# A change to a kernel

A Trainium2 kernel in raw Bass. Each change is traced through the code before it is run; then its result is given, and at the end why.

## The inputs

From the reference program:

~~~python
D_MODEL = 1024
BATCH = 1
SEQ = 512
DEPTH = 1
DEC_BATCH = 8
DEC_SEQ = 4
PAST_LEN = 2048
PAGE_SIZE = 128
HEAD_DIM = 64
NSA_HEADS = 8
NSA_KV_HEADS = 2
NSA_REP = NSA_HEADS // NSA_KV_HEADS
CMP_STRIDE = 16
CMP_BLOCK = 2 * CMP_STRIDE
CMP_HIDDEN = 2 * HEAD_DIM
SEL_BLOCK = 64
SEL_TOPN = 16
NSA_WINDOW = 512
NSA_QBLOCK = 64
DIL_HEADS = 4
DIL_CONFIGS = ((128, 1), (512, 4), (2048, 16))
N_DIL = 3
DIL_QBLOCK = 128
ROPE_THETA = 500000.0
ROPE_DIM = HEAD_DIM // 4
N_GROUPS = 4
EXPERTS_PER_GROUP = 8
N_EXPERTS = N_GROUPS * EXPERTS_PER_GROUP
EXPERT_TOPK = 2
EXPERT_FF = 256
MOE_BLOCK = 128
RMS_EPS = 1e-6
NSA_Q_DIM = NSA_HEADS * HEAD_DIM
NSA_KV_DIM = NSA_KV_HEADS * HEAD_DIM
DIL_DIM = DIL_HEADS * HEAD_DIM
SPLIT_POINTS = (NSA_Q_DIM,
                NSA_Q_DIM + 6 * NSA_KV_DIM,
                NSA_Q_DIM + 6 * NSA_KV_DIM + 3 * NSA_HEADS,
                NSA_Q_DIM + 6 * NSA_KV_DIM + 3 * NSA_HEADS + 3 * N_DIL * DIL_DIM)
~~~

The reference program's inputs, by name, type and shape:

~~~text
x_prompt: float32 [1, 512, 1024]
x_sample: float32 [8, 4, 1024]
cache_nsa_paged: float32 [1, 160, 128, 4, 2, 64]
cache_nsa_win: float32 [1, 8, 512, 2, 2, 64]
cache_dil_w128: float32 [1, 8, 128, 2, 4, 64]
cache_dil_w512: float32 [1, 8, 512, 2, 4, 64]
cache_dil_w2048: float32 [1, 8, 2048, 2, 4, 64]
page_table: int32 [8, 16]
norm_mix: float32 [1, 1024]
w_in: float32 [1, 1024, 5656]
cmp_pe_k: float32 [1, 32, 64]
cmp_w1_k: float32 [1, 2048, 128]
cmp_w2_k: float32 [1, 128, 64]
cmp_pe_v: float32 [1, 32, 64]
cmp_w1_v: float32 [1, 2048, 128]
cmp_w2_v: float32 [1, 128, 64]
w_branch_nsa: float32 [1, 512, 1024]
w_branch_dil: float32 [1, 256, 1024]
w_out: float32 [1, 1024, 1024]
norm_ffn: float32 [1, 1024]
router_grp_w: float32 [1, 1024, 4]
router_grp_b: float32 [1, 4]
router_exp_w: float32 [1, 1024, 32]
router_exp_b: float32 [1, 32]
expert_w_up: float32 [1, 32, 1024, 512]
expert_w_down: float32 [1, 32, 256, 1024]
norm_final: float32 [1024]
~~~

## The kernel

This version passes the check below. Parts that the changes do not touch are left out, as marked.

~~~python
import concourse.bass as bass
from concourse import mybir
from contextlib import ExitStack
import numpy as np
F32, I32, BF16 = mybir.dt.float32, mybir.dt.int32, mybir.dt.bfloat16
ALU, ACT, AX = mybir.AluOpType, mybir.ActivationFunctionType, mybir.AxisListType
P = 128
D = 1024
KD = D // P
TP, BS, SS = 512, 8, 4
TS = BS * SS
T = TP + TS
NT = TP // P
ROWS = [P] * NT + [TS]
HD, NH, KVH, REP = 64, 8, 2, 4
DH = 4
PAST, PAGE, NPAGE = 2048, 128, 16
STRIDE, CBLK = 16, 32
# ... lines 19 to 24 left out
C_MRG = C_DIL + 9 * DD
C_KC, C_VC, C_KS, C_VS, C_KW, C_VW = (C_KV + i * KVD for i in range(6))
WCH = C_MRG // 11
WINDOWS = (128, 512, 2048)
HALF = 8
# ... lines 30 to 32 left out
NG, EPG, NE, FF = 4, 8, 32, 256
# ... lines 34 to 63 left out
CREDIT = 1
MERGE_RING = 3
RAW = 3
class Link:
    def __init__(self, eng, sem, base=None):
        self.eng, self.sem, self.base, self.n = eng, sem, base, 0
# ... lines 70 to 78 left out
def upper_part(dve, out, src):
    return dve.tensor_copy(out, src)
def rest_part(dve, out, whole, upper):
    return dve.tensor_tensor(out, whole, upper, ALU.subtract)
def product_of_parts(pe, out, lhsT, rhs, first, last):
    a, b = lhsT, rhs
    pe.matmul(out, a[0], b[0], start=first, stop=False)
    pe.matmul(out, a[0], b[1], start=False, stop=False)
    return pe.matmul(out, a[1], b[0], start=False, stop=last)
def bc(ap, axis, shape):
    return ap.unsqueeze(axis).to_broadcast(shape)
class Program:
# ... lines 91 to 94 left out
    def sb(self, ctx, name, shape, dt=F32):
        return ctx.enter_context(self.nc.sbuf_tensor(name, shape, dt))
# ... lines 97 to 100 left out
    def ps(self, ctx, name, shape):
        return ctx.enter_context(self.nc.psum_tensor(name, shape, F32))
    def sem(self, name):
        self.used.append(self.nc.alloc_semaphore(name=name))
        return self.used[-1]
# ... lines 106 to 115 left out
    def credit(self):
# ... lines 117 to 122 left out
    def norm_and_project(self, rows, gain, s_x, s_gain, hT, hT_rest, hS, w, wu, wr, s_w, beside, tables_loaded):
        nc = self.nc
        w_in = self.i["w_in"][0]
        TURNS = C_MRG // WCH // 2
        QW = WCH // 4
        with ExitStack() as s:
            acc = self.ps(s, "proj_acc", [P, 8, 512])
            s_up = self.lsem("w_in_upper_ready")
            s_sp = self.lsem("w_in_split")
            s_mm = [self.lsem(f"proj_accumulated{u}") for u in range(2)]
            s_act = self.lsem("proj_copied_by_act")
            s_dve = self.lsem("proj_copied_by_dve")
            ms = self.sb(s, "mix_ms", [P, 2 * (NT + 1)])
            squares = rows[:, 2, 2 * D:3 * D]
            s_sq = self.sem("mix_squares_summed")
# ... lines 138 to 153 stand in the diff
                def _(sp):
                    def load(u, k):
                        sp.wait_ge(s_mm[u], (NT + 1) * k + CREDIT)
                        sp.dma_start(w[:, u, :, :], w_in[:, bass.ds((2 * k + u) * WCH, WCH)]
                                     .rearrange("(k p) c -> p k c", p=P)).then_inc(s_w[u], 16)
                    beside["on_sync"](sp)
# ... lines 160 to 167 left out
                def _(pe):
                    def chunk(u, k):
                        pe.wait_ge(s_sp, 2 * k + u + 1 + CREDIT)
# ... lines 171 to 175 left out
                            return
                        tiles_of_chunk(u, k, range(NT + 1))
                    def transposes(t):
# ... lines 179 to 185 stand in the diff
                                ins.then_inc(s_tp, 1)
                    def prompt_products(u, t, n, cs):
                        tok = slice(t * P, (t + 1) * P)
                        for c in cs:
                            ins = product_of_parts(pe, acc[:, n % 8, 0:WCH],
                                                   (hT[:, c, tok], hT_rest[:, c, tok]),
                                                   (wu[:, u, c, :], wr[u](slice(c, c + 1))), c == 0, c == KD - 1)
                        return ins
                    def tiles_of_chunk(u, k, tiles):
                        for t in tiles:
# ... lines 196 to 198 left out
                            if t < NT:
                                prompt_products(u, t, n, range(KD)).then_inc(s_mm[u], 1)
                                continue
                            for c in range(KD):
                                for j in range(4):
                                    ins = pe.matmul(acc[TS * j:TS * (j + 1), n % 8, 0:QW], hS[:, c, :],
                                                    w[:, u, c, j * QW:(j + 1) * QW], start=c == 0, stop=c == KD - 1)
                            ins.then_inc(s_mm[u], 1)
# ... lines 207 to 219 stand in the diff
                        if t + 2 <= NT:
                            transposes(t + 2)
# ... lines 222 to 227 stand in the diff
                        if n % 2 == which:
                            eng.wait_ge(s_mm[u], (NT + 1) * k + t + 1 + CREDIT)
                            if t < NT:
                                copy(rows[:, t, bass.ds((2 * k + u) * WCH, WCH)], acc[:, n % 8, 0:WCH]).then_inc(done, 1)
                                continue
                            for j in range(4):
                                ins = copy(rows[:TS, t, bass.ds((2 * k + u) * WCH + j * QW, QW)],
                                           acc[TS * j:TS * (j + 1), n % 8, 0:QW])
                            ins.then_inc(done, 1)
                @block.scalar
                def _(act):
                    def rms(t):
                        n = ROWS[t]
                        act.wait_ge(s_x[t], 16)
                        if t > 0:
                            act.wait_ge(s_sq, t)
                        act.activation(squares[:n, :], rows[:n, t, 0:D], ACT.Square, accum_out=ms[:n, t:t + 1]).then_inc(s_sq, 1)
                        act.wait_ge(s_sq, t + 1)
                        act.activation(ms[:n, t:t + 1], ms[:n, t:t + 1], ACT.Sqrt, bias=self.eps[:n, :], scale=1.0 / D).then_inc(s_rms, 1)
                    def copy_turned(t):
# ... lines 248 to 254 stand in the diff
                    for t in range(NT + 1):
                        copy_turned(t)
                        if t + 2 <= NT:
                            rms(t + 2)
                    act.wait_ge(beside["s_cast"], 2)
                    with act.Fori(0, TURNS) as i:
                        for u in range(2):
                            copies(act, 0, act.copy, s_act, u, i)
                    copies(act, 0, act.copy, s_act, 0, TURNS)
                @block.gpsimd
                def _(pool):
                    beside["on_pool"](pool)
                    pool.wait_ge(s_mm[1], NT + 1 + CREDIT)
                    self.bias_steps[0](pool)
                @block.vector
                def _(dve):
                    link = Link(dve, s_norm)
                    def norm(t):
                        n = ROWS[t]
                        dve.wait_ge(s_rms, t + 1)
                        inv = ms[:n, NT + 1 + t:NT + 2 + t]
                        link(dve.reciprocal(inv, ms[:n, t:t + 1]))
# ... lines 277 to 284 stand in the diff
                        dve.wait_ge(s_up, 2 * k + u + 1 + CREDIT)
                        for cs in ((slice(0, KD),), (slice(0, NT + 1), slice(NT + 1, KD)))[u]:
                            ins = rest_part(dve, wr[u](cs), w[:, u, cs], wu[:, u, cs])
# ... lines 288 to 296 stand in the diff
                    split_hT(NT)
                    dve.wait_ge(beside["s_cast"], 2)
                    with dve.Fori(0, TURNS) as i:
                        split(1, i)
                        copies(dve, 1, dve.tensor_copy, s_dve, 0, i)
                        split(0, i + 1)
                        copies(dve, 1, dve.tensor_copy, s_dve, 1, i)
                    for m in range(MERGE_RING):
                        self.split_merge_w(dve, m)
                    copies(dve, 1, dve.tensor_copy, s_dve, 0, TURNS)
    def load_merge_w(self, sp, m):
# ... lines 308 to 313 stand in the diff
        upper_part(dve, self.merge_w_upper[:, q], self.merge_w[:, q]).then_inc(self.s_mu, 1)
        dve.wait_ge(self.s_mu, m + 1)
        rest_part(dve, self.merge_w_rest[:, q], self.merge_w[:, q], self.merge_w_upper[:, q]).then_inc(self.s_ms, 1)
    def finish_rows(self, rows, qrot, src, kcT, vc, hT, hT_rest, sg):
        nc = self.nc
        o = self.o
        n = NCH_P
        with ExitStack() as s:
            ra = self.sb(s, "rot_products", [P, 2, 4, 3 * 8 * HALF])
            xT = self.sb(s, "pc_xT", [P, 2, 8, KVH, n])
            hid = self.sb(s, "pc_hidden", [P, 2, KVH, n])
            tp = [self.ps(s, f"pc_tp{j}", [P, 512]) for j in range(2)]
            hp = [self.ps(s, f"pc_hp{j}", [P, 512])[:, 0:KVH * n].rearrange("p (g c) -> p g c", g=KVH) for j in range(2)]
            kp = self.ps(s, "pc_kp", [P, 512])
            s_tp, s_h, s_g = self.sem("pc_transposed"), self.sem("pc_hidden_summed"), self.sem("pc_gelu_done")
            s_xT = [self.sem("pc_k_xT_copied"), self.sem("pc_v_xT_copied")]
            s_kv, s_out = self.sem("pc_compressed"), self.sem("pc_compressed_copied")
            s_qc = self.lsem("q_copied")
            s_gt = self.lsem("gates_ready")
            s_rot = [self.lsem(f"rows_rotated_by_{e}") for e in ("pool", "dve")]
# ... lines 334 to 340 stand in the diff
            HT = T // 2
            _, bias_pe, bias_copied, bias_read = self.bias_steps
            self.credit()
            with nc.Block() as block:
                @block.sync
                def _(sp):
                    def next_merge_w(ms):
# ... lines 348 to 358 stand in the diff
                        sp.dma_start(dst, src).then_inc(self.s_rows_out, 16)
                    for t in range(NT + 1):
                        sp.wait_ge(s_rot[0], 2 * (t + 1) + CREDIT)
                        sp.wait_ge(s_rot[1], t + 1 + CREDIT)
                        if t < NT:
                            tok = slice(t * P, (t + 1) * P)
                            put(o["nsa_rows_prompt"][0, 0, tok].rearrange("t c g d -> t (c g d)"),
                                rows[:, t, C_KC:C_KW])
                            put(o["nsa_win_prompt"][0, 0, tok].rearrange("t c g d -> t (c g d)"),
# ... lines 368 to 374 left out
                        else:
# ... lines 376 to 378 left out
                                rows[:TS, t, C_KW:C_GATE])
                            for g in range(3):
# ... lines 381 to 411 stand in the diff
                            for g in range(KVH):
# ... lines 413 to 423 stand in the diff
                        pe.matmul(kp[:, 0:n - 1], self.w2k[:, g, :], hid[:, 0, g, 0:n - 1], start=g == 0, stop=g == 1)
                    for g in range(KVH):
# ... lines 426 to 432 stand in the diff
                    def merge_sigmoid(m):
                        if m >= 2:
                            act.wait_ge(s_mst[m % 2], 16 * (m // 2))
                        for half in range(2):
                            n = 2 * m + half
                            act.wait_ge(s_mm, n + 1)
                            act.activation(sg[:, m % 2, half * HT:(half + 1) * HT], mg[n % 3][:, 0:HT], ACT.Sigmoid).then_inc(s_sg, 1)
                        act.wait_ge(s_sg, 2 * m + 2)
                        act.dma_start(self.merge_d[m], sg[:, m % 2, :]).then_inc(s_mst[m % 2], 16)
                    for t in range(NT + 1):
                        act.copy(qrot[:ROWS[t], t, :], rows[:ROWS[t], t, 0:QD]).then_inc(s_qc, 1)
# ... lines 444 to 460 stand in the diff
                def rotate(eng, which, n, t, r):
                    m, a, hh = r.shape[0], r.shape[1], r.shape[2]
# ... lines 463 to 480 left out
                def _(dve):
                    def split_merge_w(m):
                        dve.wait_ge(s_mm, 2 * (m - MERGE_RING) + 2)
                        self.split_merge_w(dve, m)
                    def rotate_dil(t):
                        rotate(dve, 1, t, t, rows[:ROWS[t], t, C_DIL:C_MRG].rearrange(
                            "p (a h d) -> p a h d", a=3, d=HD)[:, :, 0:2 * DH])
# ... lines 488 to 503 stand in the diff
                        split_merge_w(2 * t + 5)
                    for m in range(14, 2 * KD):
                        split_merge_w(m)
                @block.gpsimd
                def _(pool):
                    for t in range(NT + 1):
                        m = ROWS[t]
# ... lines 511 to 524 left out
    def first_loads(self, rows, gain, w):
        nc = self.nc
        w_in = self.i["w_in"][0]
        s_w = [self.lsem(f"w_in_loaded{u}") for u in range(2)]
        s_x = [self.sem(f"x_loaded{t}") for t in range(NT + 1)]
# ... lines 530 to 553 stand in the diff
            for c in range(8):
                sp.dma_start(self.page_rows[c:P:8, 0, :], self.i["page_table"].rearrange("b p -> p b"),
                             allow_slow_non_contiguous=True).then_inc(self.s_pages, 16)
# ... lines 557 to 570 left out
        def bias_products(pool):
            pool.memset(self.ones[:, :], 1.0).then_inc(s_ones, 1)
# ... lines 573 to 593 left out
        def cast_masks(pool):
            pool.wait_ge(s_id, 16)
            pool.wait_ge(s_m, 16)
            pool.tensor_copy(self.ident_b[:, :], self.ident[:, :]).then_inc(s_cast, 1)
            pool.tensor_copy(self.masks_b[:, :], self.masks_f).then_inc(s_cast, 1)
# ... lines 599 to 605 stand in the diff
        return self.ks[:parts, a:a + n]
    def r(self, name):
        a, n = R_AT[name]
# ... lines 609 to 612 left out
    def prompt_nsa(self, rows, qrot, kcT, vc, spare, oT):
        nc = self.nc
        NC = NCH_P - 1
# ... lines 616 to 618 left out
        EX = 3
# ... lines 620 to 623 left out
        with ExitStack() as s:
# ... lines 625 to 665 left out
            with nc.Block() as block:
# ... lines 667 to 787 left out
                def _(pool):
                    pool.memset(vcz[:, :, :], 0.0).then_inc(s_z, 1)
                    pool.memset(cx[:, :, :], 0.0).then_inc(s_z, 1)
                    for k in range(N):
                        n = step(k)[3]
                        pool.wait_ge(s_co, k + 1)
                        part = ex[:, k % EX, :, 0:n]
                        pool.tensor_tensor(part, part, bc(st[:, k % 8, 3, :], 2, [P, 2, n]), ALU.mult).then_inc(s_sc, 1)
                @block.scalar
                def _(act):
# ... lines 798 to 807 left out
                    def copy_pT(k):
# ... lines 809 to 812 left out
                        act.copy(pT[:, k % 2, 1, 0:n], PT[:, 1, 0:n]).then_inc(s_pc[1], 1)
                    def copy_q(c):
                        act.wait_ge(s_qt, c + 1)
                        act.copy(qT[:, c, 1, :], q_place[c][:, 1, :]).then_inc(s_qc[1], 1)
# ... lines 817 to 827 left out
                    for k in range(-4, N):
                        if 0 <= k + 2 < N:
                            exps(k + 2)
                        if k == -1:
                            act.wait_ge(s_cd, 1)
                            part = cx[:, :, :, 0:NC]
                            act.activation(part, part, ACT.Exp, scale=SCALE).then_inc(s_ce, 1)
                        if k >= 0:
                            copy_pT(k)
                        if k == 1:
                            act.wait_ge(s_ct, 1)
                            act.copy(pcT[:, 1], PT[:, 1, :].rearrange("p (c r) -> p c r", c=PAIRS)).then_inc(s_cc[1], 1)
                @block.vector
                def _(dve):
# ... lines 842 to 876 left out
                    def compressed_probs():
                        dve.wait_ge(s_ce, 1)
                        part = cx[:, :, :, 0:NC]
# ... lines 880 to 887 left out
                        dve.tensor_tensor(part, part, bc(cst[:, 1], 3, [P, 2, PAIRS * NT, NC]), ALU.mult).then_inc(s_cp, 1)
# ... lines 889 to 919 left out
    def prompt_dilated(self, rows, spare, oT):
# ... lines 921 to 924 left out
        EX = 5
# ... lines 926 to 931 left out
        with ExitStack() as s:
# ... lines 933 to 958 left out
            with nc.Block() as block:
# ... lines 960 to 969 left out
                def _(pool):
                    for k in range(N):
                        c, i, g, kb, n = step(k)
                        pool.wait_ge(s_co, k // 3 + 1)
                        part = ex[:, k % EX, :, 0:n]
                        pool.tensor_tensor(part, part, bc(st[:, k // 3 % 4, 4, g, :], 2, [P, 2, n]), ALU.mult).then_inc(s_sc, 1)
# ... lines 976 to 1040 left out
                def _(act):
# ... lines 1042 to 1055 left out
                    def copy_pT(k):
# ... lines 1057 to 1060 left out
                        act.copy(pT[:, k % 2, 1, 0:n], PT[:, 1, 0:n]).then_inc(s_pc[1], 1)
# ... lines 1062 to 1137 left out
    def load_cache(self, sp, kind, i, part):
        kv, done = self.sd_kv[kind], self.s_sd[part][kind]
# ... lines 1140 to 1230 left out
    def sample_dilated(self, oT):
# ... lines 1232 to 1235 left out
        with ExitStack() as s:
# ... lines 1237 to 1252 left out
            tp = [self.ps(s, f"sd_tp{b}", [P, 512]) for b in range(4)]
# ... lines 1254 to 1258 left out
            s_ev = [self.sem("sd_kT_by_dve"), self.sem("sd_kT_by_act")]
# ... lines 1260 to 1488 left out
    def gather_half(self, pool, g):
        half = self.i["cache_nsa_paged"][0].rearrange("n (c p) x g d -> (n c) (p x g d)", p=STRIDE // 2)
# ... lines 1491 to 1493 left out
    def sample_nsa(self, oT):
# ... lines 1495 to 1550 left out
        with ExitStack() as s:
# ... lines 1552 to 1573 left out
            tp = [self.ps(s, f"sn_tp{j}", [P, 512]) for j in range(4)]
            hp = [self.ps(s, f"sn_hp{j}", [P, 512]) for j in range(2)]
            ss = self.ps(s, "sn_ss", [P, 512])
            mc = self.ps(s, "sn_misc", [P, 512])
            s_wu, s_w = self.sem("cmp_w1_upper_ready"), self.sem("cmp_w1_split")
# ... lines 1579 to 1582 left out
            s_mm = self.sem("sn_unit_multiplied")
# ... lines 1584 to 2059 left out
    def mix(self, oT, x2, gain, places, wu, wd, h2T, h2, sq, lg, ms):
        nc = self.nc
        HT = T // 2
        HK = KD // 2
        QT = D // 4
# ... lines 2065 to 2068 left out
        with ExitStack() as s:
# ... lines 2070 to 2072 left out
            ps = self.ps(s, "mx_ps", [P, 8, 512])
            logits = ps[:, 3, 0:(NT + 1) * L].rearrange("p (t l) -> p t l", l=L)
            s_w = [self.sem(f"mx_branch_w_loaded{h}") for h in range(2)]
# ... lines 2076 to 2080 left out
            s_x = self.sem("mx_x_loaded")
            s_mt = self.sem("mx_residual_summed")
            s_xr = self.sem("mx_x2_ready")
            s_gain = self.sem("ffn_gain_loaded")
# ... lines 2085 to 2089 left out
            s_ev = [self.sem("ffn_hT_by_dve"), self.sem("ffn_hT_by_act")]
# ... lines 2091 to 2097 left out
            def turned(i, half):
                return ps[:, 4 + 2 * (i % 2) + half, :].rearrange("p (a r) -> p a r", a=4)
            with nc.Block() as block:
                @block.sync
                def _(sp):
# ... lines 2103 to 2117 left out
                    wr, bias = self.wr, self.router_bias
# ... lines 2119 to 2134 left out
                def _(pe):
# ... lines 2136 to 2146 left out
                    def residual(n):
                        if n >= 3:
                            pe.wait_ge(s_xr, n - 2)
                        for k in range(KD):
# ... lines 2151 to 2156 left out
                            t, half = divmod(n - 1, 2)
# ... lines 2158 to 2197 left out
                    pool.tensor_copy(self.ones_earlier[:, :], self.rs[:, R_AT["ones"][0]:R_AT["ones"][0] + 2 * P]).then_inc(self.s_rb, 1)
# ... lines 2199 to 2226 left out
                def _(dve):
# ... lines 2228 to 2241 left out
                    def add(n):
                        dve.wait_ge(s_mt, n + 1)
                        if n == 0:
                            for j in range(4):
                                part = x2[:TS, NT, j * QT:(j + 1) * QT]
# ... lines 2247 to 2249 left out
                        t, half = divmod(n - 1, 2)
                        part = x2[:, t, half * 512:(half + 1) * 512]
# ... lines 2252 to 2286 left out
        self.s_up = [self.lsem(f"ex_up_done{j}") for j in range(RING)]
# ... lines 2288 to 2293 left out
    def experts(self, wu, wd, aT, small, lg, x2, yg, wt, blk, turns):
# ... lines 2295 to 2301 left out
        with ExitStack() as s:
            hT = self.sb(s, "ex_hT", [P, 2, KD, P])
# ... lines 2304 to 2314 left out
            gain = self.place_at("fi_gain", [P, D])
# ... lines 2316 to 2339 left out
            ones, earlier = self.ones_earlier[:, 0:P], self.ones_earlier[:, P:2 * P]
            tp = self.ps(s, "ex_tp", [P, 2, 512])
# ... lines 2342 to 2354 left out
            s_id = [self.sem(f"rt_{which}_ids_placed") for which in ("base", "later")]
# ... lines 2356 to 2359 left out
            s_up, s_sl, s_ac, s_ta, s_at, s_dn, s_yd, s_ya = (self.s_up, self.s_sl, self.s_ac, self.s_ta, self.s_at, self.s_dn,
# ... lines 2361 to 2370 left out
            s_x = self.sem("fi_x_ready")
# ... lines 2372 to 2378 left out
            with nc.Block() as block:
# ... lines 2380 to 2426 left out
                def _(pool):
                    def gather(pair, tokens):
# ... lines 2429 to 2431 left out
                        pool.indirect_dma_start(hg[:, q, :], None, self.h2_d, bass.IndirectOffsetOnAxis(ap=tokens, axis=0),
                                                bounds_check=T - 1, oob_is_err=False).then_inc(s_hg[q], 16)
                    def scatter(pair, rows):
# ... lines 2435 to 2439 left out
                        pool.indirect_dma_start(self.y_d, bass.IndirectOffsetOnAxis(ap=rows, axis=0), ys[:, q, :], None,
                                                bounds_check=2 * T - 1, oob_is_err=False).then_inc(s_y[q], 16)
# ... lines 2442 to 2482 left out
                def _(pe):
                    def turn_h(pair):
                        p, q, k, slot, use = pair
                        pe.wait_ge(s_hg[q], 16 * k + 16)
                        for half in range(2):
                            pe.wait_ge((s_hd, s_ha)[half], p + CREDIT)
# ... lines 2489 to 2491 left out
                            ins.then_inc((s_t0, s_th[q])[half], 1)
                    def up_proj(pair):
# ... lines 2494 to 2500 left out
                        ins.then_inc(s_up[slot], 1)
# ... lines 2502 to 2529 left out
                    def tokens_of_blocks(out, words, n_blocks, which):
                        pe.wait_ge(s_id[which], 1)
# ... lines 2532 to 2560 left out
                def _(act):
                    def silu(pair):
                        p, q, k, slot, use = pair
                        act.wait_ge(s_up[slot], use + CREDIT)
                        act.activation(sl[:, q, :], up_ps[:, q, 0:FF], ACT.Silu).then_inc(s_sl, 1)
                    def copy_h(pair):
                        p, q, k, slot, use = pair
                        act.wait_ge(s_th[q], k + 1 + CREDIT)
                        act.copy(hT[:, q, 4:8, :], half_h[1]).then_inc(s_ha, 1)
                    def copy_act(pair):
                        p, q, k, slot, use = pair
                        act.wait_ge(s_ta, p + 1 + CREDIT)
                        act.copy(aT[:, q, :, :], tq[:, 0:2 * P].rearrange("p (a r) -> p a r", a=2)).then_inc(s_at, 1)
                    def copy_y(pair):
# ... lines 2575 to 2577 left out
                        act.copy(ys[:, q, 0:512], dn_ps[:, 0, :]).then_inc(s_ya, 1)
# ... lines 2579 to 2605 left out
                    act.activation(ms[:, 1, 0:1], self.eps[:, :], ACT.Sqrt).then_inc(s_t, 1)
                    act.wait_ge(s_t, 1)
                    def rms(i):
                        t = order[i]
                        n = ROWS[t]
                        act.wait_ge(s_x, i + 1)
                        act.activation(yg[:n, t, 0, :], x2[:n, t, :], ACT.Square, accum_out=ms[:n, 0, t:t + 1]).then_inc(s_sq, 1)
                        act.wait_ge(s_sq, i + 1)
                        act.activation(ms[:n, 0, t:t + 1], ms[:n, 0, t:t + 1], ACT.Sqrt, bias=self.eps[:n, :],
                                       scale=1.0 / D).then_inc(s_r, 1)
# ... lines 2616 to 2618 left out
                def _(dve):
# ... lines 2620 to 2623 left out
                    def copy_h(pair):
                        p, q, k, slot, use = pair
                        dve.wait_ge(s_t0, p + 1 + CREDIT)
                        dve.tensor_copy(hT[:, q, 0:4, :], half_h[0]).then_inc(s_hd, 1)
                    def copy_y(pair):
# ... lines 2629 to 2631 left out
                        dve.tensor_copy(ys[:, q, 512:D], dn_ps[:, 1, :]).then_inc(s_yd, 1)
# ... lines 2633 to 2667 left out
                    tt(po[:, :, :], bc(df[:, :, :].rearrange("p j t -> p (j t)"), 2, [P, N2, BLK]), bc(r("place"), 1, [P, N2, BLK]),
                       ALU.is_equal).then_inc(s_id[0], 1)
# ... lines 2670 to 2692 left out
                    ids_in(wid_over, lambda j: bo[:, j * NTT:(j + 1) * NTT], MAXOVER).then_inc(s_id[1], 1)
# ... lines 2694 to 2738 left out
                    for i, t in enumerate(order):
                        n = ROWS[t]
                        for j in range(2):
# ... lines 2742 to 2745 left out
                            else:
                                ins.then_inc(s_x, 1)
# ... lines 2748 to 2750 left out
def shape_constants():
# ... lines 2752 to 2754 left out
    cs = np.zeros((P, NT + 1, 2, HALF), np.float32)
# ... lines 2756 to 2772 left out
def sample_constants():
# ... lines 2774 to 2784 left out
    tok = seq * SS + step
# ... lines 2786 to 2827 left out
def decoder_layer(nc, ins, consts, outs):
    with ExitStack() as ctx:
# ... lines 2830 to 2838 left out
        p.eps = p.sb(ctx, "eps", [P, 1])
        p.ones = p.sb(ctx, "ones", [P, 1])
        p.merge_w_rest = p.parts_place("merge_w_rest", [P, MERGE_RING, KD, P])
# ... lines 2842 to 2849 left out
        hT_rest = p.parts_place("hT_rest", [P, KD, T])
# ... lines 2851 to 2875 left out
        p.cs = p.sb(rows_life, "cos_sin", [P, NT + 1, 2, HALF])
        rows_as_parts = p.parts_place("rows_as_parts", [P, NT + 1, C_MRG])
        rows = p.sb(rows_life, "rows", [P, NT + 1, C_MRG])
        p.x_src = [ins["x_prompt"][0, t * P:(t + 1) * P, :] for t in range(NT)]
        p.x_src.append(ins["x_sample"].rearrange("b s d -> (b s) d"))
        QR = (NT + 1) * QD
        w_upper = p.parts_place("w_in_upper", [P, 2, KD, WCH])
        p.merge_w_upper = p.parts_place("merge_w_upper", [P, MERGE_RING, KD, P], skip=4 * KD * WCH)
        place = p.sb(rows_life, "qrot_and_spare", [P, QR + NT * (QD + DD) + KD * WCH - QR])
        qrot = place[:, 0:QR].rearrange("p (t c) -> p t c", c=QD)
        spare = place[:, QR:QR + NT * (QD + DD)]
        kcT = p.sb(rows_life, "prompt_kcT", [P, NCH_P - 1])
        vc = p.sb(rows_life, "prompt_vc", [NCH_P - 1, KVD])
        with ExitStack() as source:
            rest_place = p.parts_place("w_in_rest", [P, 2 * KD - NT - 1, WCH])
            hS = p.place_at("hT_sample", [P, KD, TS], skip=4 * (2 * KD - NT - 1) * WCH)
            pc_src = p.sb(source, "prompt_cmp_source", [NCH_P, 4, STRIDE, HD])
            hT = p.sb(source, "hT_upper", [P, KD, T], F32R)
            with ExitStack() as s:
                p.masks_f, gain = rows[:, 0, 2 * D:2 * D + MASKS_WIDTH], rows[:, 1, 2 * D:3 * D]
                w_rest = (lambda cs: rest_place[:, cs],
                          lambda cs: rows_as_parts[:, cs, C_MRG - WCH:C_MRG] if cs.stop <= NT + 1
                          else rest_place[:, cs.start + KD - NT - 1:cs.stop + KD - NT - 1])
                w = p.sb(s, "w_in_chunk", [P, 2, KD, WCH])
                s_w, s_x, s_gain, beside, tables_loaded = p.first_loads(rows, gain, w)
                p.norm_and_project(rows, gain, s_x, s_gain, hT, hT_rest, hS, w, w_upper, w_rest, s_w, beside, tables_loaded)
# ... lines 2902 to 2922 left out
        wu, wd = [p.sb(ctx, "ex_w_up0", [P, 2, KD, 2 * FF])], [p.sb(ctx, "ex_w_down0", [P, 2, 2, D])]
# ... lines 2924 to 2927 left out
        with ExitStack() as s:
            p.rs = p.sb(s, "route_constants", [P, R_WIDTH])
            lg = p.sb(s, "rt_logits", [P, NT + 1, NG + NE])
            with ExitStack() as mixed:
                p.wr = p.sb(mixed, "router_w", [P, KD, NG + NE])
                p.router_bias = p.sb(mixed, "router_bias", [P, NG + NE])
                gain = p.sb(mixed, "gain_ffn", [P, D])
# ... lines 2935 to 2960 left out
    arrays, ins, consts, outs = {}, {}, {}, {}
# ... lines 2962 to 2964 left out
        ins[name] = nc.dram_tensor(f"in_{name}", a.shape, mybir.dt.from_np(a.dtype), kind="ExternalInput").ap()
# ... lines 2966 to 2974 left out
~~~

## The check

Each version is built for the chip and then run in the instruction-level simulator with its race detector on. The run must end, and the outputs must be finite and agree with the reference within bounds. A version can fail by a data race, a semaphore race, a deadlock, NaN or inf, wrong values, a read of memory that it has not written, or a refusal by the build. The simulator fills memory that was never written with NaN and refuses most reads of bytes that still belong to an earlier tile.

## Change 1, to the kernel above

~~~diff
--- before.py
+++ after.py
@@ -138,16 +138,16 @@
             s_h = self.sem("mix_h_ready")
             s_tp = self.sem("mix_transposed")
             s_ev = self.sem("mix_hT_copied")
-            s_hT = self.sem("mix_hT_split")
+            s_hT = self.sem("mix_hT_half_split")
+            s_up0, s_sp0 = self.sem("w_in_first_half_upper_ready"), self.sem("w_in_first_half_split")
             s_rms = self.sem("mix_rms_ready")
             s_norm = self.sem("mix_dve_chain")
             def turned(t, half):
                 return acc[:, ((5, 6), (7, 4))[t % 2][half], :].rearrange("p (a r) -> p a r", a=4)
-            def whole(t):
-                return rows[:, t, 0:KD * P].rearrange("p (k r) -> p k r", k=KD) if t < NT else hS[:, :, :]
             self.s_mw = [self.sem(f"merge_w_loaded{j}") for j in range(MERGE_RING)]
             self.s_mu = self.sem("merge_w_upper_ready")
             self.s_ms = self.sem("merge_w_split")
+            self.s_mm = self.sem("merge_half_summed")
             self.credit()
             with nc.Block() as block:
                 @block.sync
@@ -179,7 +179,7 @@
                         n = ROWS[t]
                         pe.wait_ge(s_h, t + 1)
                         if t >= 2:
-                            pe.wait_ge(s_ev, 2 * t - 2)
+                            pe.wait_ge(s_hT, 2 * t - 2)
                         for k in range(KD):
                             ins = pe.transpose(turned(t, k // 4)[:, k % 4, :n], rows[:n, t, D + k * P:D + (k + 1) * P], self.ident[:n, :n])
                             if k % 4 == 3:
@@ -207,13 +207,15 @@
                     pe.wait_ge(beside["s_ident"], 16)
                     transposes(0)
                     pe.wait_ge(s_hT, 1)
-                    pe.wait_ge(s_sp, 1 + CREDIT)
+                    pe.wait_ge(s_sp0, 1)
                     prompt_products(0, 0, 0, range(KD // 2))
                     transposes(1)
+                    pe.wait_ge(s_hT, 2)
+                    pe.wait_ge(s_sp, 1 + CREDIT)
                     prompt_products(0, 0, 0, range(KD // 2, KD)).then_inc(s_mm[0], 1)
                     transposes(2)
                     for t in range(1, NT + 1):
-                        pe.wait_ge(s_hT, t + 1)
+                        pe.wait_ge(s_hT, 2 * t + 2)
                         if t == NT:
                             pe.wait_ge(s_ev, 2 * (NT + 1))
                         tiles_of_chunk(0, 0, (t,))
@@ -222,6 +224,9 @@
                     with pe.Fori(0, TURNS) as i:
                         chunk(1, i)
                         chunk(0, i + 1)
+                    pe.wait_ge(self.s_ms, 1)
+                    for half in range(2):
+                        self.merge_half(pe, acc[:, 5 + half, 0:T // 2], 0, half, hT, hT_rest)
                 def copies(eng, which, copy, done, u, k):
                     for t in range(NT + 1):
                         n = 5 * u + t
@@ -248,7 +253,8 @@
                         for half in range(2):
                             act.wait_ge(s_tp, 2 * t + half + 1)
                             part = slice(4 * half, 4 * half + 4)
-                            act.copy(whole(t)[:, part, :], turned(t, half)[:, :, :ROWS[t]])
+                            if t == NT:
+                                act.copy(hS[:, part, :], turned(t, half)[:, :, :ROWS[t]])
                             act.copy(hT[:, part, t * P:t * P + ROWS[t]], turned(t, half)[:, :, :ROWS[t]]).then_inc(s_ev, 1)
                     rms(0)
                     rms(1)
@@ -277,8 +283,18 @@
                         dve.scalar_tensor_tensor(rows[:n, t, D:2 * D], rows[:n, t, 0:D], inv, gain[:n, :], ALU.mult, ALU.mult).then_inc(s_h, 1)
                     def split_hT(t):
                         tok = slice(t * P, t * P + ROWS[t])
-                        dve.wait_ge(s_ev, 2 * t + 2)
-                        rest_part(dve, hT_rest[:, :, tok], whole(t), hT[:, :, tok]).then_inc(s_hT, 1)
+                        for half in range(2):
+                            part = slice(4 * half, 4 * half + 4)
+                            dve.wait_ge(s_ev, 2 * t + half + 1)
+                            rest_part(dve, hT_rest[:, part, tok], turned(t, half)[:, :, :ROWS[t]], hT[:, part, tok]).then_inc(s_hT, 1)
+                    def split_first(half):
+                        cs = slice(half * KD // 2, (half + 1) * KD // 2)
+                        loaded, upper, done = ((beside["s_wh"], s_up0, s_sp0), (s_w[0], s_up, s_sp))[half]
+                        credit = half * CREDIT
+                        dve.wait_ge(loaded, 16 + credit)
+                        upper_part(dve, wu[:, 0, cs], w[:, 0, cs]).then_inc(upper, 1)
+                        dve.wait_ge(upper, 1 + credit)
+                        rest_part(dve, wr[0](cs), w[:, 0, cs], wu[:, 0, cs]).then_inc(done, 1)
                     def split(u, k):
                         dve.wait_ge(s_w[u], 16 * k + 16 + CREDIT)
                         upper_part(dve, wu[:, u], w[:, u]).then_inc(s_up, 1)
@@ -288,9 +304,10 @@
                         ins.then_inc(s_sp, 1)
                     dve.wait_ge(s_gain, 16)
                     norm(0)
-                    split(0, 0)
+                    split_first(0)
                     split_hT(0)
                     norm(1)
+                    split_first(1)
                     for t in range(2, NT + 1):
                         norm(t)
                         split_hT(t - 1)
@@ -308,6 +325,13 @@
         c = C_MRG + m * P
         sp.dma_start(self.merge_w[:, m % MERGE_RING], self.i["w_in"][0][:, c:c + P].rearrange("(k p) c -> p k c", p=P)
                      ).then_inc(self.s_mw[m % MERGE_RING], 16)
+    def merge_half(self, pe, out, m, half, hT, hT_rest):
+        q = m % MERGE_RING
+        tok = slice(half * T // 2, (half + 1) * T // 2)
+        for c in range(KD):
+            ins = product_of_parts(pe, out, (self.merge_w_upper[:, q, c, :], self.merge_w_rest[:, q, c, :]),
+                                   (hT[:, c, tok], hT_rest[:, c, tok]), c == 0, c == KD - 1)
+        ins.then_inc(self.s_mm, 1)
     def split_merge_w(self, dve, m):
         q = m % MERGE_RING
         dve.wait_ge(self.s_mw[q], 16 * (m // MERGE_RING) + 16)
@@ -334,7 +358,7 @@
             s_rc = [self.lsem(f"rot_chain_of_{e}") for e in ("pool", "dve")]
             mg = [self.ps(s, f"merge_ps{j}", [P, 512]) for j in range(3)]
             s_ms = self.s_ms
-            s_mm = self.sem("merge_half_summed")
+            s_mm = self.s_mm
             s_sg = self.sem("merge_gate_half_ready")
             s_mst = [self.sem(f"merge_gates_stored{j}") for j in range(2)]
             s_src = self.sem("compressor_source_copied")
@@ -348,11 +372,12 @@
                         for m in ms:
                             sp.wait_ge(s_mm, 2 * (m - MERGE_RING) + 2)
                             self.load_merge_w(sp, m)
+                    next_merge_w((3,))
                     for t in range(NT):
                         for kg in range(4):
                             c = C_KC + kg * HD
                             sp.dma_start(src[8 * t:8 * t + 8, kg], rows[:, t, c:c + HD]).then_inc(s_src, 16)
-                    next_merge_w((3, 4))
+                    next_merge_w((4, 5))
                     sp.wait_ge(s_gt, NT + 1 + CREDIT)
                     def put(dst, src):
                         self.n_rows_out += 1
@@ -381,31 +406,25 @@
                                 w = WINDOWS[g]
                                 put(o[f"dil{w}_sample"][0][:, w - SS:w].rearrange("b s c g d -> b s (c g d)"),
                                     rows[:TS, t, col_q(g) + DD:col_q(g) + 3 * DD])
-                        next_merge_w(((5, 6), (7, 8), (9, 10), (11, 12), (13, 14, 15))[t])
+                        next_merge_w(((6, 7), (8, 9), (10, 11), (12, 13), (14, 15))[t])
                 @block.tensor
                 def _(pe):
                     def merge_gate(m):
                         pe.wait_ge(s_ms, m + 1)
-                        q = m % MERGE_RING
                         for half in range(2):
                             n = 2 * m + half
                             if n >= 3:
                                 pe.wait_ge(s_sg, n - 2)
-                            tok = slice(half * HT, (half + 1) * HT)
-                            for c in range(KD):
-                                ins = product_of_parts(pe, mg[n % 3][:, 0:HT],
-                                                       (self.merge_w_upper[:, q, c, :], self.merge_w_rest[:, q, c, :]),
-                                                       (hT[:, c, tok], hT_rest[:, c, tok]), c == 0, c == KD - 1)
-                            ins.then_inc(s_mm, 1)
+                            self.merge_half(pe, mg[n % 3][:, 0:HT], m, half, hT, hT_rest)
                     def hidden(kv):
                         pe.wait_ge(s_xT[kv], 1)
                         for j in range(16):
                             ins = pe.matmul(hp[kv][:, :, 0:n - 1], self.w1[:, kv, j, :],
                                             xT[:, kv, j % 8, :, j // 8:j // 8 + n - 1], start=j == 0, stop=j == 15)
                         ins.then_inc(s_h, 1)
-                    merge_gate(0)
                     bias_pe(pe, kp)
-                    merge_gate(1)
+                    for m in (1, 2, 3):
+                        merge_gate(m)
                     pe.wait_ge(s_src, 16 * 4 * NT)
                     for kv in range(2):
                         for j in range(8):
@@ -413,11 +432,11 @@
                                 ins = pe.transpose(tp[kv][:, (2 * j + g) * n:(2 * j + g + 1) * n],
                                                    src[:, 2 * kv + g, 2 * j:2 * j + 2, :].rearrange("c a d -> c (a d)"), self.ident[:n, :n])
                         ins.then_inc(s_tp, 1)
-                    merge_gate(2)
+                    merge_gate(4)
                     hidden(0)
-                    merge_gate(3)
+                    merge_gate(5)
                     hidden(1)
-                    merge_gate(4)
+                    merge_gate(6)
                     pe.wait_ge(s_g, 2)
                     bias_read(pe)
                     for g in range(KVH):
@@ -426,7 +445,7 @@
                         ins = pe.matmul(kp[0:n - 1, P + g * HD:P + (g + 1) * HD], hid[:, 1, g, 0:n - 1], self.w2v[:, :],
                                         start=True, stop=True)
                     ins.then_inc(s_kv, 1)
-                    for m in range(5, 2 * KD):
+                    for m in range(7, 2 * KD):
                         merge_gate(m)
                 @block.scalar
                 def _(act):
@@ -444,17 +463,17 @@
                     for t in range(NT + 1):
                         g = rows[:ROWS[t], t, C_GATE:C_DIL]
                         act.activation(g, g, ACT.Sigmoid).then_inc(s_gt, 1)
-                    merge_sigmoid(0)
-                    merge_sigmoid(1)
+                    for m in range(4):
+                        merge_sigmoid(m)
                     act.wait_ge(s_tp, 2)
                     act.copy(xT[:, 1], tp[1][:, :].rearrange("p (j g c) -> p j g c", j=8, g=KVH)).then_inc(s_xT[1], 1)
-                    merge_sigmoid(2)
+                    merge_sigmoid(4)
                     bias_read(act)
                     for kv in range(2):
                         act.wait_ge(s_h, kv + 1)
                         act.activation(hid[:, kv, :, 0:n - 1], hp[kv][:, :, 0:n - 1], ACT.Gelu_apprx_tanh,
                                        bias=self.pe_bias[:, kv:kv + 1]).then_inc(s_g, 1)
-                    for m in range(3, 2 * KD):
+                    for m in range(5, 2 * KD):
                         merge_sigmoid(m)
                     for j in range(2):
                         act.wait_ge(s_mst[j], 16 * KD)
@@ -488,16 +507,16 @@
                     bias_copied(dve, kp)
                     rotate_dil(0)
                     split_merge_w(3)
+                    rotate_dil(1)
+                    split_merge_w(4)
                     dve.wait_ge(s_tp, 1)
                     dve.tensor_copy(xT[:, 0], tp[0][:, :].rearrange("p (j g c) -> p j g c", j=8, g=KVH)).then_inc(s_xT[0], 1)
-                    split_merge_w(4)
                     split_merge_w(5)
-                    rotate_dil(1)
                     split_merge_w(6)
+                    split_merge_w(7)
                     dve.wait_ge(s_kv, 1)
                     dve.tensor_copy(kcT, kp[:, 0:n - 1]).then_inc(s_out, 1)
                     dve.tensor_copy(vc, kp[0:n - 1, P:2 * P]).then_inc(s_out, 1)
-                    split_merge_w(7)
                     for t in range(2, NT + 1):
                         rotate_dil(t)
                         split_merge_w(2 * t + 4)
@@ -530,24 +549,34 @@
         s_id, s_gain, s_eps = self.sem("identity_loaded"), self.sem("gain_loaded"), self.sem("eps_and_zeros_ready")
         s_cmp, s_m, s_c = self.sem("cmp_w_loaded"), self.sem("masks_loaded"), self.sem("tables_loaded")
         s_cast = self.sem("masks_cast")
+        s_wh = self.sem("w_in_first_half_loaded")
         self.s_pages = self.sem("page_table_loaded")
+        def load_x(sp, t):
+            sp.dma_start(rows[:ROWS[t], t, 0:D], self.x_src[t]).then_inc(s_x[t], 16)
+        def load_first_half(sp, half, sem):
+            cs = slice(half * KD // 2, (half + 1) * KD // 2)
+            sp.dma_start(w[:, 0, cs, :], w_in[half * D // 2:(half + 1) * D // 2, 0:WCH].rearrange("(k p) c -> p k c", p=P)).then_inc(sem, 16)
         self.credit()
         with nc.Block() as block:
             @block.sync
             def _(sp):
-                for t in range(NT + 1):
-                    sp.dma_start(rows[:ROWS[t], t, 0:D], self.x_src[t]).then_inc(s_x[t], 16)
-                    if t == 1:
-                        sp.dma_start(w[:, 0, :, :], w_in[:, 0:WCH].rearrange("(k p) c -> p k c", p=P)).then_inc(s_w[0], 16)
+                load_x(sp, 0)
+                sp.dma_start(gain, self.i["norm_mix"][0].partition_broadcast(P)).then_inc(s_gain, 16)
+                load_first_half(sp, 0, s_wh)
+                load_x(sp, 1)
+                load_first_half(sp, 1, s_w[0])
             @block.scalar
             def _(act):
-                act.dma_start(gain, self.i["norm_mix"][0].partition_broadcast(P)).then_inc(s_gain, 16)
                 act.dma_start(self.ident[:, :], self.c["ident"]).then_inc(s_id, 16)
+                act.wait_ge(s_eps, 1)
+                act.activation(self.ones[:, :], self.eps[:, :], ACT.Sqrt)
             @block.vector
             def _(dve):
                 dve.memset(self.eps[:, :], EPS).then_inc(s_eps, 1)
                 dve.memset(self.w2k[:, :, :], 0.0).then_inc(s_eps, 1)
         def load_tables(sp):
+            for t in range(2, NT + 1):
+                load_x(sp, t)
             sp.dma_start(w[:, 1, :, :], w_in[:, WCH:2 * WCH].rearrange("(k p) c -> p k c", p=P)).then_inc(s_w[1], 16)
             sp.dma_start(self.masks_f, self.c["masks"]).then_inc(s_m, 16)
             sp.dma_start(self.cs[:, :, :, :], self.c["cos_sin"]).then_inc(s_c, 16)
@@ -599,7 +628,7 @@
         def bias_ready(act):
             act.wait_ge(s_bd, 1)
         self.bias_steps = bias_products, bias_pe, bias_copied, bias_ready
-        beside = dict(on_sync=load_tables, on_pool=cast_masks, s_ident=s_id, s_cast=s_cast)
+        beside = dict(on_sync=load_tables, on_pool=cast_masks, s_ident=s_id, s_cast=s_cast, s_wh=s_wh)
         return s_w, s_x, s_gain, beside, tables_loaded
     def k(self, name, parts=P):
         a, n = K_AT[name]
~~~

### Trace

1. The diff, hunk by hunk.
- Hunk 1: `s_hT` now counts halves; new `s_up0`, `s_sp0`, `self.s_mm`; `whole` removed.
- Hunk 2: `transposes` waits on `s_hT` instead of `s_ev`.
- Hunk 3: PE prologue waits on `s_sp0`, `s_hT >= 2`, `s_sp`, then `s_hT >= 2t+2`.
- Hunk 4: two `merge_half` calls for m=0 into `acc[:, 5]` and `acc[:, 6]`, at the end of the projection block.
- Hunk 5: ACT copies into `hS` only for t=NT.
- Hunks 6, 7: `split_hT` reads PSUM by halves; new `split_first`; DVE order.
- Hunk 8: `merge_half` helper, increments `self.s_mm`.
- Hunks 9 to 15: `finish_rows` takes `s_mm = self.s_mm`; `merge_gate(0)` removed; loads, gates, sigmoids and splits reordered.
- Hunks 16, 17: first chunk loaded in halves (`s_wh`, `s_w[0]`), gain moved to SP, x tiles 2 to 4 moved to `load_tables`, a Sqrt into `self.ones`.

2. Half splits of hT. ACT increments `s_ev` once per half. `split_hT(t)` waits `s_ev >= 2t+half+1`: t=0 waits 1, 2; t=2 waits 5, 6; t=4 waits 9, 10. Does DVE read a bank while ACT reads it? DVE reads half h only after ACT's last copy of that bank completes. For t=0, ACT is then on bank 6 while DVE is on bank 5; for t=1 the pair is 4 and 7. For t=4 the `hS` copy precedes the incrementing copy on the same ACT queue, and both only read the bank. The operands are one PSUM input and one SBUF input; the Trainium skill, "PSUM — Partial Sum Buffer", allows VectorE at most one tensor input from PSUM, so the count is legal.

3. Reuse of the transpose banks. `transposes(t)` for t>=2 waits `s_hT >= 2t-2`: t=2 waits 2, t=3 waits 4, t=4 waits 6. That is both halves of tile t-2, the last user of the same bank pair, and each `s_hT` increment follows the matching `s_ev` wait. Both readers are therefore done. Later, chunk 1 uses n = 5 to 9, banks 5, 6, 7, 0, 1, after `s_hT >= 10` at t=4. During chunk 0, tile 4 writes bank 4, last read by `split_hT(3)`, also covered by `s_hT >= 10`.

4. The prologue. Products for c=0..3 need `hT_rest[:, 0:4]` (`s_hT >= 1`) and `wu`, `wr` for c=0..3 (`s_sp0 >= 1`). `split_first(0)` waits `s_wh >= 16`, copies, waits `s_up0 >= 1`, subtracts, increments `s_sp0`. `split_first(1)` waits `s_w[0] >= 17`, `s_up >= 2`, and gives one increment each to `s_up` and `s_sp`, the same counts as the removed `split(0, 0)`, so `split(1, 0)` waiting `s_up >= 3` still fits. Can it lock? DVE order is norm(0), split_first(0), split_hT(0), norm(1), split_first(1), norm(2), split_hT(1). `transposes(1)` needs `s_h >= 2` from norm(1), which needs rms(1), issued by ACT before `copy_turned(0)`. `transposes(2)` needs norm(2), needing rms(2) after `copy_turned(0)` and x tile 2 from `load_tables`, called first on SP. No cycle forms. The reload of `w[:, 0]` waits on `s_mm[0]`, which follows both splits through PE.

5. The Sqrt into `self.ones`. It waits `s_eps >= 1`; only DVE increments that semaphore, first for `eps`. The result is overwritten by `pool.memset(self.ones...)` in the next block, after `s_mm[1] >= NT+1+CREDIT`. That increment follows tile products that follow `s_hT`, `s_ev` and so a completed later ACT copy. The pair is ordered through that chain.

6. The moved merge gate. PE waits `self.s_ms >= 1`, given by `split_merge_w(dve, 0)` after DVE's loop. It then writes `acc[:, 5, 0:272]` and `acc[:, 6, 0:272]`. Last readers of banks 5 and 6 are the copies of chunk (1, TURNS-1), n=5 by DVE and n=6 by ACT. DVE's copy precedes the split in program order; the wait for ACT's lies in lines 171 to 175, left out. `self.s_mm` stands at 2 when the block ends.

7. Who reads those halves? `merge_sigmoid(0)` waits `s_mm >= 1`, then `>= 2`, both already met, and reads `mg[0][:, 0:HT]` and `mg[1][:, 0:HT]`. `mg` is allocated inside `finish_rows` as `merge_ps0..2`; `acc` is the tensor `proj_acc`, released at the end of the `ExitStack` in `norm_and_project`. Which banks does `mg` get? `finish_rows` allocates eight one-bank tensors in order: `tp0`, `tp1`, `hp0`, `hp1`, `kp`, `mg0`, `mg1`, `mg2`. Counted from bank 0 these are 0, 1, 2, 3, 4, 5, 6, 7, so `mg[0]` falls on bank 5 and `mg[1]` on bank 6, provided allocation runs upward. The values may thus physically be in place.

8. Who writes those bytes under the name `merge_ps0` before the read? With `merge_gate(0)` removed, the writes are: `merge_gate(1)` n=2 into `mg[2]`, n=3 into `mg[0]` after `pe.wait_ge(s_sg, 1)`; `merge_gate(2)` n=4 into `mg[1]` after `s_sg >= 2`. `s_sg` reaches 1 only by the activation that reads `mg[0]` at n=0. So on every schedule the first access to `merge_ps0` is ACT's read, and likewise for `merge_ps1`. The last writer of those bytes is a matmul into `proj_acc`. Some of the kernel's other shared places go through `parts_place` and `place_at`; `mg` goes through plain `self.ps`, a fresh `nc.psum_tensor`. The simulator refuses most reads of bytes that still belong to an earlier tile, and this read is one. Should the banks not coincide, the read still meets bytes never written as `merge_ps0`.

9. Remaining order in `finish_rows`. `next_merge_w((3,))` waits `s_mm >= 2`, met; m=4 waits 4, m=5 waits 6, m=15 waits 26. `merge_gate(3)` waits `s_ms >= 4` from `split_merge_w(3)`, which needs load 3 and `bias_copied`, fed by `bias_pe`, PE's first work. SP issues the `src` copies before waiting for `s_mm >= 4`, so `s_src` is reached. DVE: split 4 needs gate 1; the `xT[:, 0]` copy needs transposes after gate 3; split 7 needs `s_mm >= 10` (gate 4) and load 7, issued after tile 0's rotations, with `rotate_dil(0)` already done. `merge_gate(6)` needs split 6 and `s_sg >= 11` at n=13, from `merge_sigmoid(5)`, which ACT runs after the Gelus; those need `hidden(1)`, before gate 6. `merge_gate(5)` at n=11 needs `s_sg >= 9`, from sigmoid 4, after the `xT[:, 1]` copy. Splits continue 8 to 13, then 14, 15. The waits resolve.

10. Weighing. Steps 2 to 5 and 9 close on printed waits; step 6 leaves one wait unseen, a possible race at most. Step 8 is certain on every schedule: `merge_sigmoid(0)` reads `merge_ps0` before anything writes it under that name, the bytes having been written as `proj_acc`. The forecast is that the run stops at that read; a pass would need the simulator to carry PSUM bytes across the two tensors.

Verdict before the run: it reads memory that it has not written, or goes out of bounds (chance of passing: 22 in 100).

### Result

The version read memory that it had not written, or went out of bounds.

~~~text
RuntimeError: Attempt to read data for psum tensor merge_ps0 (id: 7) accessed memory that's potentially conflicting with
  - proj_acc (line 102, 
~~~

## Trying a fix

Step 8 found it: id 7 belongs to `merge_ps0`, line 102 to `proj_acc`'s allocation in `ps`, and the message is cut there. `merge_ps1` would fail likewise. One PSUM tensor for both functions is a repair; carving all eight banks from it keeps the early gate.

~~~diff
--- before.py
+++ after.py
@@ -127,5 +127,5 @@
         QW = WCH // 4
         with ExitStack() as s:
-            acc = self.ps(s, "proj_acc", [P, 8, 512])
+            acc = self.proj_acc
             s_up = self.lsem("w_in_upper_ready")
             s_sp = self.lsem("w_in_split")
@@ -347,7 +347,7 @@
             xT = self.sb(s, "pc_xT", [P, 2, 8, KVH, n])
             hid = self.sb(s, "pc_hidden", [P, 2, KVH, n])
-            tp = [self.ps(s, f"pc_tp{j}", [P, 512]) for j in range(2)]
-            hp = [self.ps(s, f"pc_hp{j}", [P, 512])[:, 0:KVH * n].rearrange("p (g c) -> p g c", g=KVH) for j in range(2)]
-            kp = self.ps(s, "pc_kp", [P, 512])
+            tp = [self.proj_acc[:, j, :] for j in range(2)]
+            hp = [self.proj_acc[:, 2 + j, 0:KVH * n].rearrange("p (g c) -> p g c", g=KVH) for j in range(2)]
+            kp = self.proj_acc[:, 4, :]
             s_tp, s_h, s_g = self.sem("pc_transposed"), self.sem("pc_hidden_summed"), self.sem("pc_gelu_done")
             s_xT = [self.sem("pc_k_xT_copied"), self.sem("pc_v_xT_copied")]
@@ -357,5 +357,5 @@
             s_rot = [self.lsem(f"rows_rotated_by_{e}") for e in ("pool", "dve")]
             s_rc = [self.lsem(f"rot_chain_of_{e}") for e in ("pool", "dve")]
-            mg = [self.ps(s, f"merge_ps{j}", [P, 512]) for j in range(3)]
+            mg = [self.proj_acc[:, 5 + j, :] for j in range(3)]
             s_ms = self.s_ms
             s_mm = self.s_mm
@@ -2921,4 +2921,5 @@
             pc_src = p.sb(source, "prompt_cmp_source", [NCH_P, 4, STRIDE, HD])
             hT = p.sb(source, "hT_upper", [P, KD, T], F32R)
+            p.proj_acc = p.ps(source, "proj_acc", [P, 8, 512])
             with ExitStack() as s:
                 p.masks_f, gain = rows[:, 0, 2 * D:2 * D + MASKS_WIDTH], rows[:, 1, 2 * D:3 * D]
~~~

The first sigmoid reads banks 5 and 6 through the tensor that PE wrote, and the eight views use exactly eight banks. The tensor now lives as long as `source`; a left-out PSUM allocation inside that stack would no longer fit. That is unlikely, because `hT` and `pc_src`, also in it, serve `finish_rows`. The left-out bias steps must accept a view as `kp`. A wait fault hidden behind the read remains possible, but the printed counts close. Chance of passing: 83 in 100.

The patched version passed the check.

The run confirms that the read passes once writer and reader share one tensor; the patched version was not run on a chip. The patch removes the refused read, because gate 0 and its sigmoid now name the same bytes on any placement; it adds no wait and keeps the early gate. If `merge_ps0` and `merge_ps1` already lay on banks 5 and 6, a chip would read the same values with and without the patch, and only the check is quieted; otherwise the patch also corrects what is read. One tensor for both functions is needed only to keep the gate early: with `merge_gate(0)` inside `finish_rows`, as before the change, separate tensors passed. It gives up the separate PSUM tensors: all eight banks stay held until `source` closes. That left-out lines fit this, and that the bias steps accept the view, was guessed; the pass bears it out. No hunk was tested alone.

## Why change 1 failed

The deciding rule is the check's: most reads of bytes still belonging to an earlier tensor under a new tensor's name are refused, and this one is. Before the change, `merge_gate(0)` protected these lines, because it wrote `mg[0]` and `mg[1]` inside `finish_rows` before `merge_sigmoid(0)` read them.

On a chip the values would be right only if `merge_ps0` lay on bank 5 and `merge_ps1` on bank 6. The message, as far as it is printed, says only "potentially conflicting" with an eight-bank tensor and names no bank, so harm is unsettled (not run).

The trace in hindsight. Step 8 decided the case and holds. Step 7's bank numbering rested on a guess about allocation order, marked as such, and the message does not settle it. Step 6 left ACT's read of bank 6 to lines not printed; the patched version changes no wait there, and the check found no race. Step 9's `bias_pe` and `bias_copied` links also depend partly on left-out lines, so step 10 says too much when it has steps 2 to 5 and 9 close on printed waits. The pass of the patched version shows no deadlock in that order.

To carry over. When a producer is moved ahead of the allocation of the tensor that its reader uses, check that both name the same tensor and that it lives until the read. A fresh tensor that is read before anything is written under its own name has no value to rely on, and the check refuses most such reads where the bytes still belong to an earlier tensor.
